# A change to a kernel

A Trainium2 kernel in raw Bass. Each change is traced through the code before it is run; then its result is given, and at the end why.

## The inputs

From the reference program:

~~~python
D_MODEL = 1024
BATCH = 1
SEQ = 512
DEPTH = 2
SSM_WIDTH = D_MODEL // 4
MLSTM_WIDTH = D_MODEL // 4
NSA_WIDTH = D_MODEL // 2
D_MIX = SSM_WIDTH + MLSTM_WIDTH + NSA_WIDTH
SSM_GROUP = 16
SSM_GROUPS = SSM_WIDTH // SSM_GROUP
SSM_STATE = 64
DT_MIN = 1e-3
DT_MAX = 1e-1
MLSTM_HEADS = 4
MLSTM_HEAD_DIM = MLSTM_WIDTH // MLSTM_HEADS
MLSTM_CHUNK = 128
MLSTM_CONV = 4
NSA_HEAD_DIM = 64
NSA_HEADS = NSA_WIDTH // NSA_HEAD_DIM
NSA_KV_GROUPS = 2
NSA_KV_WIDTH = NSA_KV_GROUPS * NSA_HEAD_DIM
CMP_BLOCK = 32
CMP_STRIDE = 16
CMP_HIDDEN = 256
SEL_BLOCK = 64
SEL_TOPN = 8
WINDOW = 256
Q_BLOCK = 128
FORCE_SCORE = 1e4
NEG_INF = -1e30
ROPE_THETA = 500000.0
ROPE_DIMS = NSA_HEAD_DIM // 4
D_FF = 4 * D_MODEL
EPS = 1e-6
D_IN = SSM_WIDTH + 4 * MLSTM_WIDTH + 2 * MLSTM_HEADS + NSA_WIDTH + 6 * NSA_KV_WIDTH + 3 * NSA_HEADS
kernel_name = 'hybrid_s5_mlstm_nsa_sandwich'
F32 = jnp.float32
~~~

The reference program's inputs, by name, type and shape:

~~~text
x: float32 [1, 512, 1024]
positions: int32 [1, 512]
ln_mix_pre: float32 [2, 1024]
ln_mix_post: float32 [2, 1024]
ln_mlp_pre: float32 [2, 1024]
ln_mlp_post: float32 [2, 1024]
w_in: float32 [2, 1024, 2592]
w_out: float32 [2, 1024, 1024]
ssm_lambda_re: float32 [2, 16, 64]
ssm_lambda_im: float32 [2, 16, 64]
ssm_b_re: float32 [2, 16, 64, 16]
ssm_b_im: float32 [2, 16, 64, 16]
ssm_c_re: float32 [2, 16, 16, 64]
ssm_c_im: float32 [2, 16, 16, 64]
ssm_d: float32 [2, 256]
ssm_log_dt: float32 [2, 16]
ssm_w_glu: float32 [2, 256, 256]
mlstm_conv: float32 [2, 4, 512]
mlstm_b_i: float32 [2, 4]
mlstm_b_f: float32 [2, 4]
cmp_pe_k: float32 [2, 32, 64]
cmp_w1_k: float32 [2, 2048, 256]
cmp_w2_k: float32 [2, 256, 64]
cmp_pe_v: float32 [2, 32, 64]
cmp_w1_v: float32 [2, 2048, 256]
cmp_w2_v: float32 [2, 256, 64]
gn_ssm: float32 [2, 256]
gn_mlstm: float32 [2, 256]
gn_nsa: float32 [2, 512]
mlp_w1: float32 [2, 1024, 4096]
mlp_w2: float32 [2, 4096, 1024]
~~~

## The kernel

This version passes the check below. Parts that the changes do not touch are left out, as marked.

~~~python
from contextlib import ExitStack
import concourse.bass as bass
from concourse import mybir
F32 = mybir.dt.float32
F32R = mybir.dt.float32r
I32 = mybir.dt.int32
ALU = mybir.AluOpType
ACT = mybir.ActivationFunctionType
AX = mybir.AxisListType.X
P = 128
DEPTH, D, T = 2, 1024, 512
NT = T // P
KD = D // P
SSM, MLS, NSA = D // 4, D // 4, D // 2
NG, GH, NP_ = 16, 16, 64
NJ = NG * NP_ // P
L = P
MH, HD, KCONV = 4, 64, 4
NH, NGR = NSA // HD, 2
R = NH // NGR
CB, CS_, CHID = 32, 16, 256
NCMP = T // CS_ - CB // CS_ + 1
WIN = 256
FF = 4 * D
EPS = 1e-6
NEG = -2.0 ** 99
THETA, ROT = 500000.0, HD // 8
D_IN = SSM + 4 * MLS + 2 * MH + NSA + 6 * NGR * HD + 3 * NH
ZF = SSM + 2 * MLS
ZT = D_IN - ZF
ZV, ZO, ZI, ZFG, ZQ = 0, MLS, 2 * MLS, 2 * MLS + MH, 2 * MLS + 2 * MH
ZKC = ZQ + NSA
GW = NGR * HD
ZVC, ZKS, ZVS, ZKW, ZVW = (ZKC + n * GW for n in range(1, 6))
ZG = ZKC + 6 * GW
R_PRE, R_MLP, R_GN, R_D, R_CONV = 0, 8, 16, 24, 26
R_PEK, R_PEV = R_CONV + 4 * KCONV, R_CONV + 4 * KCONV + CB // 2
R_LR = R_PEV + CB // 2
R_LI = R_LR + NJ
R_DT = 96
NROW = R_DT + NJ
TWO_PI = 6.283185307179586
# ... lines 43 to 45 left out
ROUND = 1.5 * 2.0 ** 23
ROUND13 = 1.5 * 2.0 ** 10
PI_IN = 3.1415925
NRAW, NSPLIT = 6, 4
(S_DT, S_X, S_MAG, S_TH, S_R, S_ABS, S_SIN, S_COS, S_ARE, S_AIM, S_DEN, S_RDEN, S_E, S_GRE, S_GIM, S_RHI, S_RLO,
 S_IRE, S_IIM, S_T0, S_T1, S_T2, S_T3) = range(23)
N_PARAMS = 9
COMPRESSED, SELECTED, WINDOW = range(3)
def key_tiles(i):
    return ([(SELECTED, n) for n in range(i + 1)] + [(WINDOW, n) for n in range(max(0, i - WIN // P), i + 1)]
            + [(COMPRESSED, 0)])
def reduce_angle(dve, link, out, angle, whole):
    link(dve.tensor_scalar(whole, angle, 1.0 / TWO_PI, ROUND, ALU.mult, ALU.add))
    link(dve.tensor_scalar(whole, whole, ROUND, None, ALU.subtract))
    for c in (C1, C2, C3):
        link(dve.scalar_tensor_tensor(out, whole, -c, angle, ALU.mult, ALU.add))
        angle = out
    link(dve.tensor_scalar(out, out, PI_IN, -PI_IN, ALU.min, ALU.max))
def absolute(dve, out, x):
    return dve.scalar_tensor_tensor(out, x, -1.0, x, ALU.mult, ALU.max)
def low(dve, g, fl, fh, sq_t, s):
    dve.wait_ge(s["f_hi"], g + 1)
    dve.tensor_tensor(fl[:, g % 16], sq_t[:, g % 2], fh[:, g % 16].bitcast(F32), ALU.subtract).then_inc(s["f_lo"], 1)
def weight_units(t, layer):
    units = []
    cols = [(0, 512), (512, ZF)] + [(ZF + a, min(ZF + a + 512, D_IN)) for a in range(0, ZT, 512)]
    for a, b in cols:
        for k in range(KD):
            units.append((t["w_in"][layer, k * P:(k + 1) * P, a:b], "split", b - a))
    for name in ("cmp_w1_k", "cmp_w1_v"):
# ... lines 76 to 78 left out
    for half in range(2):
        for k in range(KD):
            units.append((t["w_out"][layer, k * P:(k + 1) * P, half * 512:half * 512 + 512], "split", 512))
    for part in range(2):
        for c in range(4):
            for k in range(KD):
                a = part * FF // 2 + c * 512
                units.append((t["mlp_w1"][layer, k * P:(k + 1) * P, a:a + 512], "split", 512))
# ... lines 87 to 91 left out
def build(nc, t, out):
    ctx = ExitStack()
    with ctx:
        at = [nc.sbuf_base]
        place = {}
        def over(name, shape, under, dt=F32):
            return nc.alloc_sbuf_tensor_at(name, shape, dt, offset=place[under])
        def sb(name, shape, dt=F32):
            place[name] = at[0]
            size = 4
            for n in shape[1:]:
                size *= n
            size = (size + 31) // 32 * 32
            tensor = nc.alloc_sbuf_tensor_at(name, shape, dt, offset=at[0])
            at[0] += size
            return tensor
        at[0] = (at[0] + 31) // 32 * 32
        h = sb("h", [P, NT, D])
        xh = sb("xh", [P, KD, T], F32R)
        xl = sb("xl", [P, KD, T], F32R)
        raw = sb("raw", [P, NRAW, 512])
        wh = sb("wh", [P, NSPLIT, 512], F32R)
# ... lines 114 to 144 left out
        w2c = sb("w2c", [P, 2, 2, HD])
        bnat = sb("bnat", [P, 2, NJ, GH])
        cnat = sb("cnat", [P, 2, 2, NP_])
        stat = sb("stat", [P, 4, NT])
        small = sb("small", [P, 24, NJ])
        shared = at[0]
        z = sb("z", [P, NT, ZT])
# ... lines 152 to 154 left out
        work = at[0]
        vr = sb("vr", [P, NJ, T])
        vi = over("vi", [P, NJ, T], "fbuf")
        ctab = sb("ctab", [P, NJ, L + 1])
        stab = sb("stab", [P, NJ, L + 1])
        bd = sb("bd", [P, 2, NJ, 32])
        bT = sb("bT", [P, 4, P], F32R)
        bTl = over("bTl", [P, 4, P], "bd", F32R)
# ... lines 163 to 169 left out
        at[0] = work
        tang = sb("tang", [P, NJ, L + 1])
        tnum = sb("tnum", [P, NJ, L + 1])
        assert at[0] <= work + NJ * T * 4
        tred = over("tred", [P, NJ, L + 1], "fbuf")
        at[0] = work
        qk = sb("qk", [P, 4, T])
# ... lines 177 to 225 left out
        ps = [ctx.enter_context(nc.psum_tensor(f"ps{n}", [P, 512], F32)) for n in range(8)]
        def sems(text):
            made = {name: ctx.enter_context(nc.semaphore(name)) for name in text.split()}
            numbers = [x.num for x in made.values()]
            assert numbers == list(range(numbers[0], numbers[0] + len(numbers)))
            return made, range(numbers[0], numbers[0] + len(numbers))
        once, _ = sems("x_landed rows_landed rows_ready rows_turned x_squared pool_made rope_ready rope_trig setup_steps stored")
        s, layer_sems = sems("""
# ... lines 234 to 245 left out
        def chain(engine, semaphore):
            count = [0]
            def link(instruction):
                count[0] += 1
                instruction.then_inc(semaphore, 1)
                engine.wait_ge(semaphore, count[0])
            return link
# ... lines 253 to 256 left out
        with nc.Block() as block:
            @block.sync
            def _(sp):
# ... lines 260 to 276 left out
                for one in range(DEPTH):
                    conv = t["mlstm_conv"][one].rearrange("k (c p) -> (k c) p", p=P)
                    sp.dma_start(prow[R_CONV:R_CONV + conv.shape[0], one, :], conv).then_inc(once["rows_landed"], 16)
                sp.dma_start(dt8[R_DT:R_DT + NJ, :, :], t["ssm_log_dt"].rearrange("l (j g) -> j l g", g=2),
                             allow_slow_non_contiguous=True).then_inc(once["rows_landed"], 16)
                sp.wait_ge(once["x_landed"], 32)
# ... lines 283 to 285 left out
                def keep_where(tile, pattern, base, mult, fill, op=ALU.is_ge):
                    link(pool.affine_select(out=tile, in_=tile, pattern=pattern, base=base,
                                            channel_multiplier=mult, compare_op=op, fill=fill))
# ... lines 289 to 315 left out
            N_POOL = 14 + 2 + ROT + 17 + 1
            @block.vector
            def _(dve):
# ... lines 319 to 322 left out
                    link(dve.tensor_reduce(par[:, parity:parity + 1], bones[:, GH * parity:P:2 * GH], AX, ALU.add))
                link(dve.tensor_scalar(par[:, 0:2], par[:, 0:2], float(GH), None, ALU.mult))
                link(dve.tensor_scalar(par[:, 2:4], par[:, 0:2], -1.0, None, ALU.mult))
                link(dve.tensor_copy(identr[:], ident[:]))
                link(dve.tensor_scalar(onesr[:], ident[:], 0.0, 1.0, ALU.mult, ALU.add))
                link(dve.tensor_copy(wmaskT[:], wmaskT_f[:]))
                link(dve.tensor_copy(cmaskT[:], cmaskT_f[:]))
                dve.wait_ge(once["x_landed"], 32)
                link(dve.tensor_copy(posf[:], posi[:]))
                link(dve.tensor_tensor(sinr[:], posf[:].unsqueeze(2).to_broadcast([P, NT, ROT]),
                                       small[:, 0:1, :].to_broadcast([P, NT, ROT]), ALU.mult))
                reduce_angle(dve, link, sinr[:], sinr[:], cosr[:])
                absolute(dve, cosr[:], sinr[:]).then_inc(once["rope_ready"], 1)
                dve.wait_ge(once["rows_landed"], 16 * (11 + DEPTH))
                dve.tensor_copy(prow[R_DT:R_DT + NJ, :, :].rearrange("j l (g p) -> j l g p", g=2),
                                dt8[R_DT:R_DT + NJ, :, :].unsqueeze(3).to_broadcast([NJ, DEPTH, 2, NP_])).then_inc(
                    once["rows_ready"], 1)
                dve.wait_ge(once["rows_turned"], 1)
                link(dve.tensor_copy(pcols[:], ps[7][:, 0:DEPTH * NROW].rearrange("p (l n) -> p l n", l=DEPTH)))
            @block.tensor
            def _(pe):
                pe.wait_ge(once["rows_ready"], 1)
                for one in range(DEPTH):
                    last = pe.transpose(ps[7][:, one * NROW:(one + 1) * NROW], prow[:, one], ident[0:NROW, 0:NROW])
                last.then_inc(once["rows_turned"], 1)
            @block.scalar
            def _(act):
                act.wait_ge(once["rope_ready"], 1)
                act.activation(cosr[:], cosr[:], ACT.Sin, bias=consts[:, 0:1], scale=-1.0).then_inc(once["rope_trig"], 1)
                act.activation(sinr[:], sinr[:], ACT.Sin).then_inc(once["rope_trig"], 1)
                act.wait_ge(once["rope_trig"], 2)
                act.wait_ge(once["x_landed"], 32)
                for i in range(NT):
                    act.activation(junk[:], h[:, i], ACT.Square, accum_out=stat[:, 0, i:i + 1]).then_inc(once["x_squared"], 1)
                    act.wait_ge(once["x_squared"], i + 1)
        with nc.Fori(0, DEPTH) as layer:
            with nc.Block() as block:
                units, widths = weight_units(t, layer)
                splits = [n for n, unit in enumerate(units) if unit[1] == "split"]
                wholes = [n for n, unit in enumerate(units) if unit[1] == "whole"]
                order = {n: k for kind in (splits, wholes) for k, n in enumerate(kind)}
                N_SPLIT = len(splits)
                def unit_tile(n, ring=None):
                    return raw[:, n % NRAW, 0:units[n][2]]
                def landed(engine, n):
                    engine.wait_ge(raw_landed[n % NRAW], 16 * (n // NRAW + 1))
                blocks = []
                first = 0
                for n, width in enumerate(widths):
                    blocks.append((first, KD, n < 2, width))
                    first += KD
                for part in (("out",), ("up", "down"), ("up", "down")):
                    for what in part:
                        for _ in range(4 if what == "up" else 2):
                            deep = FF // 2 // P if what == "down" else KD
                            blocks.append((first, deep, what == "up", 512))
                            first += deep
                assert first == N_SPLIT
                B_IN, B_OUT = 0, 6
                in_banks = [4, 2, 4, 4, 4, 4]
                B_UP, B_DOWN = (8, 14), (12, 18)
                N_IN = 6 * KD
                tile_of = [NT - 1 - v // NGR for v in range(NT * NGR)]
                att = [(v, kind, n) for v in range(NT * NGR) for kind, n in key_tiles(tile_of[v])]
                att_end = [sum(x[0] <= v for x in att) for v in range(NT * NGR)]
                LAG = 3
                begin = [0] + att_end[:-1]
                pace = (begin[-1] - 3) / (R * (NT * NGR - 1) - 1)
                maxima_after, diagonals_after = {}, {}
                for head in range(R * (NT * NGR - 1)):
                    n = int(head * pace)
                    v, r = 1 + head // R, head % R
                    maxima_after.setdefault(n, []).append((v, r))
                    if r == R - 1:
                        assert n <= begin[v] - 2
                        diagonals_after.setdefault(max(n, begin[v - 1]), []).append(v)
                N_VA = 4 + 1 + 2 * NT + 2
                @block.sync
                def _(sp):
                    def load(tile, src, slow=False, landed="params_landed"):
                        params.append(sp.dma_start(tile, src, allow_slow_non_contiguous=slow).then_inc(s[landed], 16))
                    def load_unit(n):
                        src, kind, width = units[n]
                        tile = unit_tile(n)
                        if kind == "whole":
                            tile = tile.rearrange("p (j c) -> p j c", j=2)
                        sp.dma_start(tile, src).then_inc(raw_landed[n % NRAW], 16)
                    params = []
                    for n in range(NRAW):
                        load_unit(n)
                    load(bnat[:, 0], t["ssm_b_re"][layer].rearrange("(j g) p h -> (g p) j h", g=2))
                    load(bnat[:, 1], t["ssm_b_im"][layer].rearrange("(j g) p h -> (g p) j h", g=2))
                    load(cnat[:, 0], t["ssm_c_re"][layer].rearrange("(c g) h p -> (g h) c p", c=2))
                    load(cnat[:, 1], t["ssm_c_im"][layer].rearrange("(c g) h p -> (g h) c p", c=2))
                    load(gateb[:, 0:1], t["mlstm_b_i"][layer].unsqueeze(1), True)
                    load(gateb[:, 1:2], t["mlstm_b_f"][layer].unsqueeze(1), True)
                    load(wglu[:], t["ssm_w_glu"][layer].rearrange("(c p) n -> p c n", p=P))
                    load(w2c[:, 0], t["cmp_w2_k"][layer].rearrange("(c p) n -> p c n", p=P))
                    load(w2c[:, 1], t["cmp_w2_v"][layer].rearrange("(c p) n -> p c n", p=P))
                    assert len(params) == N_PARAMS
                    for n in range(NRAW, len(units)):
                        before = n - NRAW
                        sp.wait_ge(s["w_lo" if units[before][1] == "split" else "whole_used"], order[before] + 1)
                        if n == N_IN:
                            sp.wait_ge(s["s5_bu"], NJ)
                            for a, gains in enumerate(("ln_mix_post", "ln_mlp_post")):
                                sp.dma_start(gpost[:, a], t[gains][layer].partition_broadcast(P)).then_inc(s["gains_landed"], 16)
                        load_unit(n)
                @block.gpsimd
                def _(pool):
                    def split_low(k):
                        pool.wait_ge(s["w_hi"], k + 1)
                        n = splits[k]
                        width = units[n][2]
                        pool.tensor_tensor(wl[:, k % NSPLIT, 0:width], unit_tile(n), wh[:, k % NSPLIT, 0:width].bitcast(F32),
                                           ALU.subtract).then_inc(s["w_lo"], 1)
                    pool.memset(qkr[:, :, 0:KCONV - 1], 0.0).then_inc(s["m_pad"], 1)
                    for k in range(N_IN):
                        split_low(k)
                    pool.wait_ge(s["s5_ypre"], 2)
                    conv_link = chain(pool, s["conv_steps"])
                    for n in range(2, 4):
                        for k in range(KCONV):
                            tap = pcol[:, R_CONV + 4 * k + n:R_CONV + 4 * k + n + 1].to_broadcast([P, T])
                            into = ctmp[:] if k else qk[:, n]
                            conv_link(pool.tensor_tensor(into, qkr[:, n, k:k + T], tap, ALU.mult))
                            if k:
                                last = pool.tensor_tensor(qk[:, n], qk[:, n], ctmp[:], ALU.add)
                                if k < KCONV - 1:
                                    conv_link(last)
                        last.then_inc(s["m_conv_k"], 1)
# ... lines 454 to 475 left out
                    def diagonals(v):
                        slot = v % 2
                        pool.wait_ge(s["n_max"], R * (v + 1))
                        if v >= 2:
                            pool.wait_ge(s["n_shifted"], att_end[v - 2])
                        for kind in (COMPRESSED, WINDOW):
                            shift = am[:, v % 4].rearrange("p (r k) -> p k r", k=3)[:, kind].unsqueeze(2)
                            pool.tensor_tensor(diag[:, slot, kind], nident[:].unsqueeze(1).to_broadcast([P, R, P]),
                                               shift.to_broadcast([P, R, P]), ALU.mult).then_inc(s["n_diag_rest"], 1)
                    def summed(v):
                        i, g = tile_of[v], v % NGR
                        to = ytok[:, i, MLS + g * R * HD:MLS + (g + 1) * R * HD].rearrange("p (r d) -> p r d", r=R)
                        pool.wait_ge(s["n_o"], v + 1)
                        pool.tensor_tensor(to, prod[:, v % 2, :, 0], prod[:, v % 2, :, 1], ALU.add).then_inc(s["n_y"], 1)
                        pool.wait_ge(s["n_y"], 2 * v + 1)
                        pool.tensor_tensor(to, to, prod[:, v % 2, :, 2], ALU.add).then_inc(s["n_y"], 1)
                    for k in range(N_IN, N_IN + NSPLIT - 1):
                        split_low(k)
                    diagonals(0)
                    for n in range(len(att) + LAG):
                        if n - LAG + 1 in att_end:
                            summed(att_end.index(n - LAG + 1))
                        for v in diagonals_after.get(n, ()):
                            diagonals(v)
# ... lines 500 to 509 left out
                def _(act):
                    link = chain(act, s["act_steps"])
                    def split_high(k):
                        n = splits[k]
                        width = units[n][2]
                        landed(act, n)
                        if k >= NSPLIT:
                            act.wait_ge(s["w_used"], k - NSPLIT + 1)
                        act.activation(wh[:, k % NSPLIT, 0:width], unit_tile(n), ACT.Copy).then_inc(s["w_hi"], 1)
# ... lines 519 to 532 left out
                    def product_done(engine, b):
                        engine.wait_ge(s["w_used"], blocks[b][0] + blocks[b][1])
                    squared = [0]
                    def square(src, into, squares=junk):
                        if squared[0]:
                            act.wait_ge(s["ssq"], squared[0])
                        act.activation(squares[:, 0:src.shape[-1]], src, ACT.Square, accum_out=into).then_inc(s["ssq"], 1)
                        squared[0] += 1
                    def root(n):
                        act.wait_ge(s["msq"], n + 1)
                        act.activation(stat[:, 2, :], stat[:, 1, :], ACT.Sqrt).then_inc(s["rms"], 1)
                    def stream_squares(before):
                        for i in range(NT):
                            act.wait_ge(s["h_new"], before + i + 1)
                            square(h[:, i], stat[:, 0, i:i + 1])
                    def turned_high(first, gains, count0):
                        for k in range(KD):
                            act.wait_ge(s["turned"], first + k + 1)
                            act.activation(xh[:, k], ps[k][:], ACT.Identity, scale=pcol[:, gains + k:gains + k + 1]).then_inc(
                                s["x_hi"], 1)
# ... lines 553 to 567 left out
                    def take_half(b):
                        product_done(act, b)
                        for i in range(NT):
                            last = act.activation(fbuf[:, i, 512 * (b % 2):512 * (b % 2) + 512], ps[4 * (b % 2) + i][:], ACT.Copy)
                        last.then_inc(s["evacuated"], 1)
                    def s5_dt():
                        act.activation(small[:, S_DT], pcol[:, R_DT:R_DT + NJ], ACT.Exp).then_inc(s["s5_dt"], 1)
                    def s5_trig():
                        act.wait_ge(s["s5_ang"], 1)
                        act.activation(small[:, S_MAG], small[:, S_X], ACT.Exp)
                        act.activation(small[:, S_SIN], small[:, S_R], ACT.Sin)
                        act.activation(small[:, S_COS], small[:, S_ABS], ACT.Sin, bias=consts[:, 0:1], scale=-1.0).then_inc(
                            s["s5_trig"], 1)
                    def s5_tables():
                        act.wait_ge(s["s5_phase"], 2)
                        act.activation(stab[:], tred[:], ACT.Sin).then_inc(s["s5_table"], 1)
                        act.activation(ctab[:], tang[:], ACT.Sin, bias=consts[:, 0:1], scale=-1.0).then_inc(s["s5_table"], 1)
                    root(0)
                    for k in range(NSPLIT - 1):
                        split_high(k)
                    act.wait_ge(s["cols_ready"], 1)
                    turned_high(0, R_PRE, 0)
                    s5_dt()
                    splits_for(range(B_IN, B_OUT), take_in, {6: s5_trig, 12: s5_tables}, done=NSPLIT - 1)
                    for n in range(2):
                        act.wait_ge(s["s5_ypre"], n + 1)
                        act.activation(tmp[:, 2 + n], tmp[:, n], ACT.Gelu_apprx_tanh).then_inc(s["s5_gelu"], 1)
                    for n in range(2):
                        act.wait_ge(s["s5_glu"], n + 1)
                        act.activation(tmp[:, n], ps[6 + n][:], ACT.Sigmoid).then_inc(s["s5_sig"], 1)
                    for n in range(2):
                        act.wait_ge(s["s5_ms"], n + 1)
                        act.activation(tmp[:, n], ps[4 + n][:], ACT.Sqrt, bias=consts[:, 1:2]).then_inc(s["s5_rt"], 1)
                    act.wait_ge(s["m_fx"], 1)
                    link(act.activation(rows[:, 6], rows[:, 6], ACT.Exp, scale=-1.0))
                    act.activation(rows[:, 6], rows[:, 6], ACT.Ln, bias=1.0).then_inc(s["m_ln"], 1)
                    act.wait_ge(s["m_rows"], 1)
                    act.activation(rows[:, 5:8], rows[:, 5:8], ACT.Exp).then_inc(s["m_exp"], 1)
                    for n in range(4):
                        act.wait_ge(s["whole_used"], len(wholes))
                        act.activation(hg[:, n], ps[6][:, n * NGR * NCMP:(n + 1) * NGR * NCMP], ACT.Gelu_apprx_tanh).then_inc(s["n_hid"], 1)
                    for n in range(4):
                        act.wait_ge(s["m_conv" if n < 2 else "m_conv_k"], n % 2 + 1)
                        act.activation(qk[:, n], qk[:, n], ACT.Silu).then_inc(s["m_qk"], 1)
                    act.wait_ge(s["s5_done"], 2)
                    act.activation(so[:], z[:, :, ZO:ZO + MLS], ACT.Sigmoid).then_inc(s["m_so"], 1)
                    act.activation(gate[:], z[:, :, ZG:ZG + 3 * NH], ACT.Sigmoid).then_inc(s["n_gate"], 1)
                    for head in range(MH):
                        act.wait_ge(s["m_arg"], head + 1)
                        act.activation(wT[:, head], wT[:, head], ACT.Exp).then_inc(s["m_w"], 1)
                    act.wait_ge(s["n_rope"], 2)
                    for i in range(NT):
                        act.activation(qa[:, i].rearrange("p r g d -> p g r d"),
                                       z[:, i, ZQ:ZQ + NSA].rearrange("p (g r d) -> p g r d", g=NGR, r=R),
                                       ACT.Copy).then_inc(s["n_qa"], 1)
                    for r in range(R):
                        act.wait_ge(s["n_qT"], r + 1)
                        act.activation(qh[:, r], ps[r][:], ACT.Copy).then_inc(s["n_q"], 1)
                    for n in range(2):
                        act.wait_ge(s["n_kT"], n + 3)
                        act.wait_ge(s["n_va"], 1)
                        for g in range(NGR):
                            rows_ = slice(g * HD, (g + 1) * HD)
                            last = act.activation(ksh[rows_, n, g], ps[5 + n][rows_, :], ACT.Copy)
                        last.then_inc(s["n_kh"], 1)
                    act.wait_ge(s["n_kcT"], 1)
                    act.wait_ge(s["n_va"], N_VA - 1)
                    for g in range(NGR):
                        rows_ = slice(g * HD, (g + 1) * HD)
                        last = act.activation(kch[rows_, g, 0:NCMP], ps[7][rows_, 0:NCMP], ACT.Copy)
                    last.then_inc(s["n_kch"], 1)
                    def head_squares(v):
                        act.wait_ge(s["n_y"], 2 * (v + 1))
                        act.activation(gsq[:, tile_of[v]], ytok[:, tile_of[v]], ACT.Square).then_inc(s["g_sq"], 1)
                    for k in range(N_IN, N_IN + NSPLIT - 1):
                        split_high(k)
                    for n in range(len(att)):
                        act.wait_ge(s["n_shifted"], n + 1)
                        if n >= 4:
                            act.wait_ge(s["n_av"], n - 3)
                        act.activation(pT[:, n % 4], ps[2 + n % 4][:].rearrange("p (r q) -> p r q", r=R), ACT.Exp,
                                       scale=HD ** -0.5).then_inc(s["n_exp"], 1)
                        if n - LAG - 2 in att_end[1:-1:NGR]:
                            head_squares(att_end.index(n - LAG - 2))
                    head_squares(NT * NGR - 1)
                    act.wait_ge(s["g_ms"], 1)
                    act.activation(gst[:, 1], gst[:, 0], ACT.Sqrt).then_inc(s["g_rt"], 1)
                    for k in range(2):
                        act.activation(xh[:, k], su[:, k], ACT.Copy).then_inc(s["x_hi"], 1)
                    for k in range(2, KD):
                        act.wait_ge(s["turned"], KD + k - 1)
                        act.activation(xh[:, k], ps[k][:], ACT.Identity, scale=pcol[:, R_GN + k:R_GN + k + 1]).then_inc(
                            s["x_hi"], 1)
                    def take_out(b):
                        product_done(act, b)
                        half = b - B_OUT
                        for i in range(NT):
                            square(ps[4 * (b % 2) + i][:], stat[:, 3 * half, i:i + 1], junkz)
                        if half == 1:
                            root(1)
                            stream_squares(0)
                            root(2)
                            turned_high(2 * KD - 2, R_MLP, 0)
                    def take_down(b):
                        half = b - B_DOWN[1]
                        for i in range(NT):
                            act.wait_ge(s["f_sum"], NT * half + i + 1)
                            square(fbuf[:, i, 512 * half:512 * half + 512], stat[:, 3 * half, i:i + 1])
                        if half == 1:
                            root(3)
                    def take_up(part):
                        def take(b):
                            product_done(act, b)
                            for n in range(4):
                                f = 4 * (b - B_UP[part]) + n
                                g = 16 * part + f
                                if g >= 2:
                                    act.wait_ge(s["f_sq"], g - 1)
                                act.activation(act_t[:, g % 2], ps[4 * (b % 2) + n][:], ACT.Relu).then_inc(s["f_relu"], 1)
                                if g >= 1 and f >= 1:
                                    high(g - 1)
                            if b == B_UP[part] + 3:
                                high(16 * part + 15)
                        return take
                    def high(g):
                        act.wait_ge(s["f_sq"], g + 1)
                        if g == 16:
                            product_done(act, B_DOWN[0] + 1)
                        act.activation(fh[:, g % 16], sq_t[:, g % 2], ACT.Copy).then_inc(s["f_hi"], 1)
                    def take(b):
                        if b < B_UP[0]:
                            take_out(b)
                        elif b < B_DOWN[0]:
                            take_up(0)(b)
                        elif b < B_UP[1]:
                            take_half(b)
                        elif b < B_DOWN[1]:
                            take_up(1)(b)
                        else:
                            take_down(b)
                    splits_for(range(B_OUT, len(blocks)), take, done=NSPLIT - 1)
                    stream_squares(NT)
                    act.wait_ge(s["ssq"], squared[0])
                @block.vector
                def _(dve):
                    link = chain(dve, s["dve_steps"])
                    def tt(out_, a, b, op):
                        return dve.tensor_tensor(out_, a, b, op)
                    SQUARES = (0, 2 * NT, 3 * NT, 5 * NT)
                    def root_mean(n):
                        if n:
                            dve.wait_ge(s["ssq"], SQUARES[n])
                        if n % 2:
                            link(tt(stat[:, 0, :], stat[:, 0, :], stat[:, 3, :], ALU.add))
                        dve.tensor_scalar(stat[:, 1, :], stat[:, 0, :], 1.0 / D, EPS, ALU.mult, ALU.add).then_inc(s["msq"], 1)
                        dve.wait_ge(s["rms"], n + 1)
                        link(dve.reciprocal(stat[:, 1, :], stat[:, 2, :]))
                    def pre_norm(n):
                        root_mean(n)
                        for i in range(NT):
                            dve.tensor_scalar(fbuf[:, i], h[:, i], stat[:, 1, i:i + 1], None, ALU.mult).then_inc(s["normed"], 1)
                    def turned_low(first, gains):
                        for k in range(KD):
                            dve.wait_ge(s["x_hi"], first + k + 1)
                            dve.scalar_tensor_tensor(xl[:, k], ps[k][:], pcol[:, gains + k:gains + k + 1], xh[:, k].bitcast(F32),
                                                     ALU.mult, ALU.subtract).then_inc(s["x_lo"], 1)
                    def post_norm(n, which):
                        root_mean(n)
                        for i in range(NT):
                            if which:
                                dve.wait_ge(s["f_gain"], NT + i + 1)
                            dve.scalar_tensor_tensor(h[:, i], fbuf[:, i], stat[:, 1, i:i + 1], h[:, i], ALU.mult,
                                                     ALU.add).then_inc(s["h_new"], 1)
                    def sm_(n):
                        return small[:, n]
# ... lines 743 to 745 left out
                    turned_low(0, R_PRE)
                    lr, li = pcol[:, R_LR:R_LR + NJ], pcol[:, R_LI:R_LI + NJ]
                    dve.wait_ge(s["s5_dt"], 1)
                    link(tt(sm_(S_X), lr, sm_(S_DT), ALU.mult))
# ... lines 750 to 754 left out
                    link(tt(sm_(S_RLO), sm_(S_R), sm_(S_RHI), ALU.subtract))
                    table = [P, NJ, L + 1]
                    stepb = steps[:].unsqueeze(1).to_broadcast(table)
                    link(tt(tang[:], sm_(S_RHI).unsqueeze(2).to_broadcast(table), stepb, ALU.mult))
# ... lines 759 to 778 left out
                    link(dve.memset(bd[:], 0.0))
                    wide = [P, NJ, GH]
                    gre, gim = (sm_(n).unsqueeze(2).to_broadcast(wide) for n in (S_GRE, S_GIM))
                    t0 = tmp[:, 0, 0:NJ * GH].rearrange("p (j c) -> p j c", j=NJ)
                    t1 = tmp[:, 1, 0:NJ * GH].rearrange("p (j c) -> p j c", j=NJ)
                    for part, (a, b), op in ((0, (0, 1), ALU.add), (1, (1, 0), ALU.subtract)):
                        link(tt(t0, gre, bnat[:, a], ALU.mult))
# ... lines 786 to 808 left out
                    def by_chunk(ap):
                        return ap.rearrange("p (c l) -> p c l", c=NT)
                    def cos_sin(j):
                        return (ctab[:, j, 0:L].unsqueeze(1).to_broadcast(chunked),
                                stab[:, j, 0:L].unsqueeze(1).to_broadcast(chunked))
                    for j in range(NJ):
                        cos_, sin_ = cos_sin(j)
                        dve.wait_ge(s["s5_bu"], j + 1)
# ... lines 817 to 825 left out
                    for c in range(NT):
                        for j in range(NJ):
                            decay = sm_(S_MAG)[:, j:j + 1].to_broadcast([P, L])
                            for v, start in ((vr, S_IRE), (vi, S_IIM)):
# ... lines 830 to 833 left out
                        if c < NT - 1:
# ... lines 835 to 840 left out
                            link(tt(sm_(S_IIM), sm_(S_T2), sm_(S_T3), ALU.add))
                    for j in range(NJ):
                        cos_, sin_ = cos_sin(j)
                        re_, im_ = by_chunk(vr[:, j]), by_chunk(vi[:, j])
# ... lines 845 to 850 left out
                        dve.wait_ge(s["s5_x"], j + 1)
                    dve.wait_ge(s["s5_x"], NJ)
                    def rope(x, heads):
                        shape = [P, NT, heads, ROT]
                        size = NT * heads * ROT
                        ts = [rtmp[:, n, 0:size].rearrange("p (i a c) -> p i a c", i=NT, a=heads) for n in range(4)]
                        cos_, sin_ = (v[:].unsqueeze(2).to_broadcast(shape) for v in (cosr, sinr))
                        x1, x2 = x[:, :, :, 0:ROT], x[:, :, :, ROT:2 * ROT]
                        tt(ts[0], x1, cos_, ALU.mult)
                        tt(ts[1], x2, sin_, ALU.mult)
                        tt(ts[2], x2, cos_, ALU.mult)
                        link(tt(ts[3], x1, sin_, ALU.mult))
                        tt(x1, ts[0], ts[1], ALU.subtract)
                        return tt(x2, ts[2], ts[3], ALU.add)
# ... lines 865 to 1006 left out
                    def diagonals(v):
                        slot = v % 2
                        if v >= 2:
                            dve.wait_ge(s["n_shifted"], att_end[v - 2])
                        dve.wait_ge(s["n_max"], R * (v + 1))
                        shift = am[:, v % 4].rearrange("p (r k) -> p k r", k=3)[:, SELECTED].unsqueeze(2)
                        tt(diag[:, slot, SELECTED], nident[:].unsqueeze(1).to_broadcast([P, R, P]),
                           shift.to_broadcast([P, R, P]), ALU.mult).then_inc(s["n_diag"], 1)
                    def gated(v):
                        i, g, slot = tile_of[v], v % NGR, v % 2
                        dve.wait_ge(s["n_av"], att_end[v])
                        if v >= 2:
                            dve.wait_ge(s["n_y"], 2 * (v - 1))
# ... lines 1020 to 1035 left out
                    diagonals(0)
                    for n in range(len(att) + LAG):
                        if n - LAG + 1 in att_end:
                            gated(att_end.index(n - LAG + 1))
                        for v, r in maxima_after.get(n, ()):
                            maxima(v, r)
# ... lines 1042 to 1054 left out
                    for k in range(2):
                        dve.wait_ge(s["x_hi"], KD + k + 1)
                        tt(xl[:, k], su[:, k], xh[:, k].bitcast(F32), ALU.subtract).then_inc(s["x_lo"], 1)
                    for k in range(2, KD):
                        dve.wait_ge(s["x_hi"], KD + k + 1)
                        dve.scalar_tensor_tensor(xl[:, k], ps[k][:], pcol[:, R_GN + k:R_GN + k + 1], xh[:, k].bitcast(F32),
                                                 ALU.mult, ALU.subtract).then_inc(s["x_lo"], 1)
# ... lines 1062 to 1071 left out
                    pre_norm(2)
                    turned_low(2 * KD, R_MLP)
                    for part in range(2):
                        for g in range(16 * part, 16 * part + 16):
# ... lines 1076 to 1092 left out
                def _(pe):
                    def product(b, inputs=None, between=()):
                        first, deep, on_features, width = blocks[b]
                        group = 4 * (b % 2) if b >= B_OUT else 0
                        between = dict(between)
                        def bank_free(k, n):
                            if 0 < b < B_OUT and k == 0:
                                pe.wait_ge(s["bank_out"], sum(in_banks[:b - 1]) + min(n, in_banks[b - 1] - 1) + 1)
                        def bank_done(k, n, last):
                            if b < B_OUT and k == deep - 1 and n < in_banks[b] - 1:
                                last.then_inc(s["bank_done"], 1)
                        hi, lo = (fh, fl) if b in (B_DOWN[0], B_DOWN[0] + 1, B_DOWN[1], B_DOWN[1] + 1) else (xh, xl)
                        for k in range(deep):
                            unit = first + k
                            slot = unit % NSPLIT
                            pe.wait_ge(s["w_lo"], unit + 1)
                            if inputs:
                                pe.wait_ge(s[inputs[0]], inputs[1] + max(k + 1, inputs[2]))
                            if on_features:
                                for n in range(width // P):
                                    cols = slice(n * P, (n + 1) * P)
                                    bank_free(k, n)
                                    for m, (w, x) in enumerate(((wh, hi), (wh, lo), (wl, hi))):
                                        last = pe.matmul(ps[group + n][:], w[:, slot, cols], x[:, k], start=k == 0 and m == 0,
                                                         stop=k == deep - 1 and m == 2)
                                    bank_done(k, n, last)
                            else:
                                for i in range(NT):
                                    rows_ = slice(i * P, (i + 1) * P)
                                    bank_free(k, i)
                                    for m, (x, w) in enumerate(((hi, wh), (hi, wl), (lo, wh))):
                                        last = pe.matmul(ps[group + i][:, 0:width], x[:, k, rows_], w[:, slot, 0:width],
                                                         start=k == 0 and m == 0, stop=k == deep - 1 and m == 2)
                                    bank_done(k, i, last)
                            last.then_inc(s["w_used"], 1)
                            if k in between:
                                between[k]()
                    def turn(src, bank, count, ready, before, order=range(NT)):
                        for n, i in enumerate(order):
                            pe.wait_ge(s[ready], before + n + 1)
                            for k in range(count):
                                last = pe.transpose(ps[bank + k][:, i * P:(i + 1) * P], src[:, i, k * P:(k + 1) * P], ident[:])
                                if n == NT - 1:
                                    last.then_inc(s["turned"], 1)
                    turn(fbuf, 0, KD, "normed", 0)
                    def s5_turn():
                        pe.wait_ge(s["x_lo"], KD)
                        pe.wait_ge(s["s5_nat"], 1)
                        for n in range(4):
                            last = pe.transpose(ps[4][:, n * P:(n + 1) * P],
                                                bd[:, n // 2, 4 * (n % 2):4 * (n % 2) + 4].rearrange("p j c -> p (j c)"),
                                                ident[:])
                        last.then_inc(s["s5_natT"], 1)
                        for n in range(4):
                            last = pe.transpose(ps[5][:, n * P:(n + 1) * P], cb[:, n // 2, n % 2], ident[:])
                        last.then_inc(s["s5_natT"], 1)
                    def s5_input(j):
                        def run():
                            if j == 0:
                                pe.wait_ge(s["s5_mats"], 1)
                            if j >= 2:
                                pe.wait_ge(s["s5_rot"], j - 1)
                            rows_ = slice(32 * (j % 4), 32 * (j % 4) + 32)
                            for part in range(2):
                                mat = slice(2 * part + j // 4, 2 * part + j // 4 + 1)
                                for m, (w, x) in enumerate(((bT, suh), (bT, sul), (bTl, suh))):
                                    last = pe.matmul(ps[4 + 2 * (j % 2) + part][:], w[rows_, mat.start], x[rows_, j // 4],
                                                     start=m == 0, stop=m == 2)
                            last.then_inc(s["s5_bu"], 1)
                        return run
                    s5_steps = {2 * KD - 1: s5_turn}
                    s5_steps.update({2 * KD + 1 + j: s5_input(j) for j in range(NJ)})
                    for b in range(B_OUT):
                        product(b, ("x_lo", 0, 4) if b == 0 else None,
                                {k - b * KD: step for k, step in s5_steps.items() if k // KD == b})
                    for n in range(2):
                        for q in range(4):
                            rows_ = slice(32 * q, 32 * q + 32)
                            pe.wait_ge(s["s5_x"], 4 * n + q + 1)
                            for part, v in enumerate((vr, vi)):
                                last = pe.matmul(ps[4 + n][rows_, :], cT[:, part, n, rows_], v[:, 4 * n + q], start=part == 0,
                                                 stop=part == 1)
                        last.then_inc(s["s5_y"], 1)
                    pe.wait_ge(s["bank_out"], sum(in_banks))
                    for n, a in enumerate((ZI, ZFG)):
                        for i in range(NT):
                            last = pe.transpose(ps[n][0:MH, i * P:(i + 1) * P], z[:, i, a:a + MH], ident[:])
                    last.then_inc(s["m_gateT"], 1)
                    def keys_turned(bank, a):
                        for i in range(NT):
                            last = pe.transpose(ps[bank][:, i * P:(i + 1) * P], z[:, i, a:a + GW], ident[:])
                        last.then_inc(s["n_kT"], 1)
                    pe.wait_ge(s["n_rope"], 1)
                    keys_turned(2, ZKC)
                    keys_turned(3, ZVC)
                    pe.wait_ge(s["s5_gelu"], 2)
                    for m in range(2):
                        for c in range(2):
                            last = pe.matmul(ps[6 + m][:], wglu[:, c, m * P:(m + 1) * P], tmp[:, 2 + c], start=c == 0, stop=c == 1)
                        last.then_inc(s["s5_glu"], 1)
                    for m in range(2):
                        pe.wait_ge(s["s5_sq"], m + 1)
                        pe.matmul(ps[4 + m][:], bones[:], tmp[:, m], start=True, stop=True).then_inc(s["s5_ms"], 1)
                    pe.wait_ge(s["s5_sig"], 2)
                    pe.wait_ge(s["n_flat"], 2)
                    for k, n in enumerate(wholes):
                        kv, j0 = k // (len(wholes) // 2), 2 * (k % (len(wholes) // 2))
                        pe.wait_ge(raw_landed[n % NRAW], 16 * (n // NRAW + 1))
                        for jj in range(2):
                            for c in range(2):
                                col = (2 * kv + c) * NGR * NCMP
                                last = pe.matmul(ps[6][:, col:col + NGR * NCMP],
                                                 raw[:, n % NRAW, jj * CHID + c * P:jj * CHID + (c + 1) * P],
                                                 flat[:, kv, j0 + jj].rearrange("p g n -> p (g n)"),
                                                 start=k == 0 and jj == 0 and c == 0, stop=j0 + jj == CB // 2 - 1,
                                                 skip_group_check=True)
                        last.then_inc(s["whole_used"], 1)
                    pe.wait_ge(s["m_exp"], 1)
                    for a, row in enumerate((0, 5, 6, 7)):
                        for c in range(NT):
                            col = (a * NT + c) * MH
                            pe.transpose(ps[2][:, col:col + MH], rows[:, row, c * L:(c + 1) * L], ident[0:MH, 0:MH])
                    for a in range(2):
                        last = pe.matmul(ps[3][:, a * NT:(a + 1) * NT], sel2[:, a], rows[:, 5, L - 1:T:L], start=True, stop=True)
                    last.then_inc(s["m_colT"], 1)
                    pe.wait_ge(s["s5_rt"], 2)
                    pe.wait_ge(s["n_hid"], 4)
                    for head in range(MH):
                        pe.matmul(ps[4 + head][:], sel[:, head], rows[:, 4], start=True, stop=True).then_inc(s["m_bc"], 1)
                    pe.wait_ge(s["m_qk"], 4)
                    for n in range(2):
                        for c in range(NT):
                            last = pe.transpose(ps[n][:, c * L:(c + 1) * L], qk[:, 2 + n, c * L:(c + 1) * L], ident[:])
                        last.then_inc(s["m_kT"], 1)
                    for head in range(MH):
                        pe.wait_ge(s["m_arg"], head + 1)
                        rows_ = slice(HD * (head % 2), HD * (head % 2) + HD)
# ... lines 1230 to 1278 left out
                    def scores(v, r):
                        i, g = tile_of[v], v % NGR
                        n_win = min(i + 1, WIN // P + 1)
                        bank = 0 if v else 2 * r
                        if v:
                            pe.wait_ge(s["n_max"], R * v + r)
                        q = qh[:, r, i * P:(i + 1) * P]
                        pe.matmul(ps[bank][:, 0:(i + 1) * P], q, ksh[:, 0, g, 0:(i + 1) * P], start=True, stop=True)
                        pe.matmul(ps[bank + 1][:, 0:n_win * P], q, ksh[:, 1, g, (i + 1 - n_win) * P:(i + 1) * P], start=True,
                                  stop=True)
                        pe.matmul(ps[bank + 1][:, 384:384 + 32], q, kch[:, g, 0:32], start=True, stop=True).then_inc(
                            s["n_score"], 1)
                    def shifted(n):
                        v, kind, tile = att[n]
                        i, g, slot = tile_of[v], v % NGR, v % 2
                        cols = slice(tile * P, (tile + 1) * P)
# ... lines 1295 to 1320 left out
                    def values(n):
                        v, kind, tile = att[n]
                        g = v % NGR
                        pe.wait_ge(s["n_exp"], n + 1)
                        first = n == 0 or att[n - 1][0] != v
                        if first and v:
                            pe.wait_ge(s["n_o"], v)
                        final = n + 1 == att_end[v]
                        val = vca[:, g] if kind == COMPRESSED else vsw[:, kind - SELECTED, tile, g]
                        for r in range(R):
# ... lines 1331 to 1336 left out
                    for r in range(R):
                        scores(0, r)
                    for n in range(len(att) + LAG):
                        if n < len(att):
                            shifted(n)
                        under_way = n < len(att) and n >= LAG and att[n - LAG][0] == att[n][0]
                        if under_way:
                            for v, r in maxima_after.get(n, ()):
                                scores(v, r)
                        if n >= LAG:
                            values(n - LAG)
                        if not under_way:
                            for v, r in maxima_after.get(n, ()):
                                scores(v, r)
                    turn(ytok, 2, KD - 2, "g_y", 0, tile_of[::NGR])
                    for b in range(B_OUT, B_OUT + 2):
                        product(b, ("x_lo", KD, 4) if b == B_OUT else None)
                    turn(fbuf, 0, KD, "normed", NT)
                    for part in range(2):
                        for n in range(4):
# ... lines 1357 to 1359 left out
                            elif n >= 2:
                                pe.wait_ge(s["f_sq"], 16 * part + 4 * (n - 1))
                            product(b, ("x_lo", 2 * KD, 4) if b == B_UP[0] else None)
                        pe.wait_ge(s["f_sq"], 16 * part + 12)
                        product(B_DOWN[part], ("f_lo", 16 * part, 0))
# ... lines 1365 to 1368 left out
            def _(sp):
                sp.dma_start(out[0].rearrange("(i p) d -> p i d", p=P), h[:]).then_inc(once["stored"], 16)
                sp.wait_ge(once["stored"], 16)
def kernel(**inputs):
# ... lines 1373 to 1377 left out
    for name, value in inputs.items():
        a = np.ascontiguousarray(value)
        arrays[f"in_{name}"] = a
        tensors[name] = nc.dram_tensor(f"in_{name}", a.shape, mybir.dt.from_np(a.dtype), kind="ExternalInput").ap()
    out = nc.dram_tensor("out", (1, T, D), F32, kind="ExternalOutput").ap()
# ... lines 1383 to 1386 left out
~~~

## The check

Each version is built for the chip and then run in the instruction-level simulator with its race detector on. The run must end, and the outputs must be finite and agree with the reference within bounds. A version can fail by a data race, a semaphore race, a deadlock, NaN or inf, wrong values, a read of memory that it has not written, or a refusal by the build. The simulator fills memory that was never written with NaN and refuses most reads of bytes that still belong to an earlier tile.

## Change 1, to the kernel above

~~~diff
--- before.py
+++ after.py
@@ -385,7 +385,7 @@
                 tile_of = [NT - 1 - v // NGR for v in range(NT * NGR)]
                 att = [(v, kind, n) for v in range(NT * NGR) for kind, n in key_tiles(tile_of[v])]
                 att_end = [sum(x[0] <= v for x in att) for v in range(NT * NGR)]
-                LAG = 3
+                LAG = 4
                 begin = [0] + att_end[:-1]
                 pace = (begin[-1] - 3) / (R * (NT * NGR - 1) - 1)
                 maxima_after, diagonals_after = {}, {}
~~~

### Trace

1. The single hunk changes `LAG` from 3 to 4. It touches the PE loop `range(len(att) + LAG)` with `under_way` and `values(n - LAG)`, the `gated` calls on DVE, the `summed` calls on Pool and the `head_squares` trigger on ACT. The buffers include the ring `pT[:, n % 4]` and banks `ps[2 + n % 4]`; the semaphores include `n_shifted`, `n_exp`, `n_av`, `n_o`, `n_y`, `n_max`, `n_diag`, `n_diag_rest`, `g_sq`. `begin`, `pace`, `maxima_after` and `diagonals_after` do not contain `LAG`.

2. Sizes. `tile_of` = [3,3,2,2,1,1,0,0]. `key_tiles(3)` has 4+3+1 = 8 entries, `key_tiles(2)` 3+3+1 = 7, `key_tiles(1)` 2+2+1 = 5, `key_tiles(0)` 3. So `len(att)` = 46 and `att_end` = [8,16,23,30,35,40,43,46]. `pace` = 40/27.

3. PE order with `LAG` = 4. Trips 0 to 3 issue `shifted(0..3)`. Trip 4 issues `shifted(4)` and then `values(0)`. In general `shifted(n)` now precedes `values(n-4)`; with 3, `values(n-4)` was issued on trip n-1, ahead of `shifted(n)`. Trips 46 to 49 issue `values(42..45)`, so all 46 are still covered.

4. The `pT` ring. ACT at trip n runs `act.wait_ge(s["n_shifted"], n + 1)`, then for n >= 4 `act.wait_ge(s["n_av"], n - 3)`, then the Exp with `then_inc(s["n_exp"], 1)`. Does the Exp of trip 4 overwrite `pT[:, 0]` before `values(0)` reads it? It needs `n_av` >= 1, the count that `gated` also reads as `att_end[v]` finished value steps. `values(0)` waits for `n_exp` >= 1 only, given by the Exp of trip 0. The `n_av` wait is unchanged and keeps the slot guarded.

5. The bank ring. ACT reads `ps[2]` at trips 0, 4, 8 and so on to 44, so `shifted(4)` refills the bank that Exp 0 reads. What puts that write after Exp 0? With `LAG` = 3 the printed `pe.wait_ge(s["n_exp"], n + 1)` in `values(0)` stood on trip 3, before `shifted(4)`. With `LAG` = 4 it stands after `shifted(4)`. On trips 0 to 4 the other printed PE wait is `pe.wait_ge(s["n_max"], R * v + r)` in `scores`; it counts `maxima` on DVE, and the printed DVE waits of this loop that depend on an Exp, that of `gated(0)` among them, come later.

6. The body of `shifted` (lines 1295 to 1320) is left out, so a wait of its own on `n_exp` can be neither confirmed nor excluded. On the printed lines, the TensorE write of `shifted(4)` into `ps[2]` and the ScalarE read of Exp 0 have no semaphore between them. The same holds in the middle (`shifted(20)` against Exp 16, with only `values(15)`, `n_exp` >= 16, behind it) and at the end (`shifted(45)` against Exp 41 in `ps[3]`). The Trainium skill, "PSUM — Partial Sum Buffer", states that two engines on one bank and quadrant collide without arbitration, whatever the columns.

7. Is there a cycle around `gated`? `gated(v)` runs at trip `att_end[v] + 3` and waits for `n_av` >= `att_end[v]`; PE issues `values(att_end[v]-1)` on that same trip. `values(att_end[v])` waits for `n_o` >= v+1 one trip later. `scores` on trip n needs the `maxima` of the previous head, issued at an earlier DVE trip because `pace` exceeds 1. Each of these waits points to the same trip or an earlier one.

8. Diagonals. `diagonals_after` places v=1 at trip 4, v=2 at 10, v=3 at 16, v=4 at 23, v=5 at 30, v=6 at 35, v=7 at 40. Each precedes `begin[v]` = 8, 16, 23, 30, 35, 40, 43. The tightest is v=7: `gated(5)` and `summed(5)` move from trip 42 to 43, still after the diagonals of trip 40. `gated(4)` at 38 needs `values(34)` on PE trip 38, before `shifted(40)`. No loop forms there.

9. `head_squares`. The test `n - LAG - 2 in [16, 30, 40]` fires at n = 22, 36, 46. The ACT loop is `range(len(att))`, which ends at 45; with 3 the triggers were 21, 35, 45. So `head_squares(5)` is never issued: `gsq[:, 1]` is not written in this layer, and `g_sq` reaches 3 where it reached 4. `head_squares(1)` at 22 needs `n_y` >= 4 from `summed(1)` at trip 19, which is reachable. The waiter on `g_sq` is in left-out lines 1042 to 1054; the loss surfaces only after the attention loop, as a hang if all four counts are awaited, otherwise as a read of unwritten `gsq`.

10. Two faults stand. The dropped `head_squares(5)` is certain on every schedule but is met only after trip 45. The unordered reuse of `ps[2]` is a missing ordering edge, not a matter of timing, and is met at trip 4 of layer 0, subject to the left-out body of `shifted`. The version is expected to fail, first by the data race on `ps[2]`, with a hang on `g_sq` as the next most likely outcome.

Verdict before the run: it fails with a data race (chance of passing: 2 in 100).

### Result

The version read memory that it had not written, or went out of bounds.

~~~text
RuntimeError: Attempt to read data for sbuf tensor gsq_142 (id: 99) accessed memory that's potentially conflicting with
  - z_90 (line 105, 
~~~

## Trying a fix

Step 9 found it: `head_squares(5)` is never issued, so `gsq[:, 1]` stays unwritten. The refused tensor is `gsq_142`, id 99; `z_90` overlaps it, line 105 belongs to that cut entry. The last trigger must fall inside `range(len(att))`; trip 45 is possible.

~~~diff
--- before.py
+++ after.py
@@ -648,6 +648,6 @@
                         act.activation(pT[:, n % 4], ps[2 + n % 4][:].rearrange("p (r q) -> p r q", r=R), ACT.Exp,
                                        scale=HD ** -0.5).then_inc(s["n_exp"], 1)
-                        if n - LAG - 2 in att_end[1:-1:NGR]:
-                            head_squares(att_end.index(n - LAG - 2))
+                        if n - LAG - 1 in att_end[1:-1:NGR]:
+                            head_squares(att_end.index(n - LAG - 1))
                     head_squares(NT * NGR - 1)
                     act.wait_ge(s["g_ms"], 1)
~~~

With `LAG` = 4 the triggers are 21, 35 and 45, so all four squares are issued in tile order. `head_squares(5)` waits for `n_y` >= 12 after Exp 45. `summed(5)` stands on trip 43 and needs only `values(39)`, so no cycle forms. The run came past the attention loop without a report on `ps[2]`, which makes a wait in the left-out body of `shifted` likely. A fault behind the first remains a small risk. Chance of passing: 93 in 100.

The patched version passed the check.

The run confirms that the moved trigger suffices in the simulator; the patched version was not run on a chip. It cures the fault and keeps `LAG = 4`. It gives up one trip of slack between `summed` and the squares. "Must fall inside" is false: a call after the loop would also do. "needs only `values(39)`" is false too: `gated(5)` also waits for `n_y`. The increment of `n_o` that `summed(5)` waits for is in left-out lines, so it is the run, not the printed code alone, that shows that no cycle forms. The tail `head_squares(NT * NGR - 1)` still catches no other dropped trigger.

## Why change 1 failed

The deciding rule is in the check: the simulator refuses most reads of bytes that still belong to an earlier tile. The left-out reader likely takes tile 1 once `g_sq` reaches 3, a count supplied by `head_squares(7)`. Before the change, 40+3+2 = 45 was the last trip. A chip would be harmed too: leftover bytes would pass as tile 1's squares, and any later wait for a fourth count would never be met.

The trace in hindsight. Step 9 found the cause, and the counts of steps 2, 8 and 9 are right. Step 10 ranked it wrongly: it called the reuse of `ps[2]` "a missing ordering edge, not a matter of timing", although step 6 said a wait inside `shifted` "can be neither confirmed nor excluded". A fault resting on the absence of an unseen wait was put above one called "certain on every schedule". No race was reported in the failing run, and the patched version passed with `LAG = 4` and `shifted` untouched, so that order is likely supplied in the left-out lines.

Step 10 also named "a hang on `g_sq`" as next most likely. Step 9 had left the other outcome open, a read of unwritten `gsq`. Its split, a hang "if all four counts are awaited, otherwise" a read, is false: a reader that waits count by count can await all four and still read the unwritten slice at the third. The printed `turn(ytok, 2, KD - 2, "g_y", 0, tile_of[::NGR])` shows the later transposes taking tiles one at a time, in the order 3, 2, 1, 0, which hints at a wait per tile; the wait on `g_sq` itself is not printed.

To carry over. When a pipeline lag constant changes, recompute every trigger of the form `n - LAG - c in ...` against the range of its own loop, and check that the tail after the loop picks up what falls off. If one producer drops out, follow the counted semaphore in order: a later increment can release the read of the unwritten slice before any wait hangs.
